# A change to a kernel

A Trainium2 kernel in Tile for eight cores. Each change is traced through the code before it is run; then its result is given, and at the end why.

## The inputs

From the reference program:

~~~python
D_MODEL = 1024
BATCH = 1
SEQ = 256
DEPTH = 2
N_A_LAYERS = DEPTH // 2
N_B_LAYERS = DEPTH - N_A_LAYERS
A_CHUNK = 128
A_GROUPS = 8
A_WIDTH = 2 * D_MODEL
A_GROUP_DIM = A_WIDTH // A_GROUPS
B_HEADS = 16
B_HEAD_DIM = D_MODEL // B_HEADS
B_BLOCK = 256
B_TOPK = 3
B_QCHUNK = 32
N_EXPERTS = 64
TOP_K = 8
N_GROUPS = 8
TOPK_GROUPS = 4
EXPERT_DIM = 256
SHARED_DIM = 256
ROUTED_SCALE = 2.5
MOE_ROW_BLOCK = 128
RMS_EPS = 1e-6
LN_EPS = 1e-5
NEG_INF = -1e30
kernel_name = 'hybrid_gmlp_moba_moe_yoco'
_drawn_inputs = setup_float32
def setup_float32(seed: int = 0) -> dict:
    key = jax.random.key(0)
    ks = jax.random.split(key, 32)
    f32 = jnp.float32
    def nrm(k, shape, s):
        return jax.random.normal(k, shape, f32) * s
    D = D_MODEL
    return {
        'x': nrm(ks[0], (BATCH, SEQ, D), 1.0),
        'c': nrm(ks[1], (BATCH, D), 1.0),
        'ada_w': nrm(ks[2], (DEPTH, D, 6 * D), 0.2 * D ** -0.5),
        'ada_b': nrm(ks[3], (DEPTH, 6 * D), 0.02),
        'norm_mix': 1.0 + nrm(ks[4], (DEPTH, D), 0.02),
        'norm_ffn': 1.0 + nrm(ks[5], (DEPTH, D), 0.02),
        'a_w_in': nrm(ks[6], (N_A_LAYERS, D, 2 * A_WIDTH), D ** -0.5),
        'a_b_in': nrm(ks[7], (N_A_LAYERS, 2 * A_WIDTH), 0.02),
        'a_ln_g': 1.0 + nrm(ks[8], (N_A_LAYERS, A_WIDTH), 0.02),
        'a_ln_b': nrm(ks[9], (N_A_LAYERS, A_WIDTH), 0.02),
        'a_w_s': nrm(ks[10], (N_A_LAYERS, A_GROUPS, A_CHUNK, A_CHUNK), 0.5 * A_CHUNK ** -0.5),
        'a_b_s': 1.0 + nrm(ks[11], (N_A_LAYERS, A_GROUPS, A_CHUNK), 0.02),
        'a_w_out': nrm(ks[12], (N_A_LAYERS, A_WIDTH, D), A_WIDTH ** -0.5),
        'kv_norm': 1.0 + nrm(ks[13], (D,), 0.02),
        'kv_ada_w': nrm(ks[14], (D, 2 * D), 0.2 * D ** -0.5),
        'kv_ada_b': nrm(ks[15], (2 * D,), 0.02),
        'kv_w_k': nrm(ks[16], (D, D), D ** -0.5),
        'kv_w_v': nrm(ks[17], (D, D), D ** -0.5),
        'b_w_q': nrm(ks[18], (N_B_LAYERS, D, D), D ** -0.5),
        'b_w_o': nrm(ks[19], (N_B_LAYERS, D, D), D ** -0.5),
        'moe_router': nrm(ks[20], (DEPTH, D, N_EXPERTS), D ** -0.5),
        'moe_bias': nrm(ks[21], (DEPTH, N_EXPERTS), 0.01),
        'moe_w_gate': nrm(ks[22], (DEPTH, N_EXPERTS, D, EXPERT_DIM), D ** -0.5),
        'moe_w_up': nrm(ks[23], (DEPTH, N_EXPERTS, D, EXPERT_DIM), D ** -0.5),
        'moe_w_down': nrm(ks[24], (DEPTH, N_EXPERTS, EXPERT_DIM, D), EXPERT_DIM ** -0.5),
        'sh_w_gate': nrm(ks[25], (DEPTH, D, SHARED_DIM), D ** -0.5),
        'sh_w_up': nrm(ks[26], (DEPTH, D, SHARED_DIM), D ** -0.5),
        'sh_w_down': nrm(ks[27], (DEPTH, SHARED_DIM, D), SHARED_DIM ** -0.5),
        'final_norm': 1.0 + nrm(ks[28], (D,), 0.02),
    }
def setup_float32(seed=0):
    import zlib
    import numpy as np
    out = dict(_drawn_inputs(seed))
    spreads = {}
    factors = {'norm_mix': 8.0,
     'norm_ffn': 3.374,
     'a_b_in': 8.0,
     'a_ln_g': 8.0,
     'a_ln_b': 8.0,
     'a_b_s': 8.0,
     'kv_norm': 8.0,
     'kv_ada_w': 3.145,
     'kv_ada_b': 8.0,
     'final_norm': 2.739}
    for name, (base, spread) in spreads.items():
        noise = np.random.default_rng([zlib.crc32(name.encode()), seed]).standard_normal(out[name].shape)
        drawn = base * np.exp(spread * noise) if base else spread * noise
        out[name] = __import__('jax').numpy.asarray(drawn.astype(out[name].dtype))
    for name, factor in factors.items():
        out[name] = (out[name] * factor).astype(out[name].dtype)
    return out
def setup_inputs():
    return {k: jnp.asarray(v).astype(jnp.bfloat16) for k, v in setup_float32(0).items()}
~~~

## The kernel

This version passes the check below.

~~~python
from contextlib import ExitStack
from concourse import mybir, bass
BF = mybir.dt.bfloat16
F16 = mybir.dt.float16
F32 = mybir.dt.float32
AF = mybir.ActivationFunctionType
ALU = mybir.AluOpType
AX = mybir.AxisListType
W = ("core_a", "core_b", "hbm")
G = [list(range(8))]
NEXP = 9
def input_shard_spec():
    return {
        "c": (None, W),
        "ada_w": (None, W, None),
        "kv_ada_w": (W, None),
        "a_ln_g": (None, W),
        "a_ln_b": (None, W),
        "a_w_s": (None, W, None, None),
        "a_b_s": (None, W, None),
        "a_w_out": (None, W, None),
        "kv_w_k": (None, W),
        "kv_w_v": (None, W),
        "b_w_q": (None, None, W),
        "b_w_o": (None, W, None),
        "moe_w_gate": (None, W, None, None),
        "moe_w_up": (None, W, None, None),
        "moe_w_down": (None, W, None, None),
        "sh_w_gate": (None, None, W),
        "sh_w_up": (None, None, W),
        "sh_w_down": (None, W, None),
    }
def kernel(tc, ins, outs):
    nc = tc.nc
    es = ExitStack()
    with es:
        cst = es.enter_context(tc.tile_pool(name="cst", bufs=1))
        exp = es.enter_context(tc.tile_pool(name="exp", bufs=NEXP))
        wk = es.enter_context(tc.tile_pool(name="wk", bufs=2))
        ps = es.enter_context(tc.tile_pool(name="ps", bufs=4, space=bass.MemoryType.PSUM))
        pacc = es.enter_context(tc.tile_pool(name="pacc", bufs=1, space=bass.MemoryType.PSUM))
        def T(shape, dt, name):
            return cst.tile(shape, dt, name=name)
        def bank(name):
            return ps.tile([128, 512], F32, name=name, tag="bk")
        def bankh(name, dt=F16):
            return ps.tile([128, 1024], dt, name=name, tag="bk")
        def accs(name):
            return [pacc.tile([128, 512], F32, name=f"{name}{i}", tag=f"acc{i}") for i in range(4)]
        adaA_d = T([128, 8, 16], F32, "adaA_d")
        adaB_d = T([128, 8, 32], F32, "adaB_d")
        adaC_d = T([128, 8, 64], F32, "adaC_d")
        bn_d = T([128, 8, 12], F32, "bn_d")
        wt_d = [T([8, 8, 32], F16, f"wt_d{l}") for l in range(2)]
        XB = T([128, 4, 2048], F16, "XB")
        XD = T([128, 1, 2048], F16, "XD")
        def xv_(t, i):
            return t[:, i, :].rearrange("p (a b) -> p a b", a=8)
        ag_d = [xv_(XB, 0), xv_(XB, 1), xv_(XB, 0)]
        rs_d = [xv_(XB, 2), xv_(XB, 3), xv_(XB, 2), xv_(XD, 0)]
        fin_d = XB[0:32].rearrange("p a b -> p (a b)").bitcast(BF).rearrange("p (r d) -> p r d", r=8)
        shared = [adaA_d, adaB_d, adaC_d, bn_d, *wt_d, XB, XD]
        cc = es.enter_context(tc.collective(replica_groups=G, shared_outs=[t[:] for t in shared], sems=14))
        es.enter_context(tc.manual_schedule())
        semi = iter(cc.sems)
        def xchg(dst, src, **kw):
            s = next(semi)
            inc = cc.remote_dma_broadcast_einops(dst, src, remote_sem=s, **kw)
            cc.wait_inc(s, inc, acquire=[dst])
        def ag(dst, src):
            xchg(dst, src, repeat="R p f -> S p R f")
        def agk(dst, src):
            xchg(dst.rearrange("p k (r t) -> p k r t", r=8), src, repeat="R p k f -> S p k R f")
        def a2a(dst, src):
            xchg(dst, src, rearrange="R p S f -> S p R f")
        SYNC = mybir.DependencyInfo(mybir.DependencyClass.Sync, mybir.DependencyReason.DATA)
        gates = []
        def gate(inst):
            gates.append(inst)
        def bulk(out, in_):
            i = nc.sync.dma_start(out=out, in_=in_)
            for g in gates:
                tc.add_manual_dep(i.ins, g.ins.name, SYNC, reason="pace")
            gates.clear()
            return i
        def warm(n, w=None):
            if n:
                p = bank(f"p_warm{len(warm_n)}")
                warm_n.append(1)
                for j in range(n):
                    nc.tensor.matmul(out=p[:, 0:128], lhsT=onesb[:], rhs=onesb[:], start=True, stop=True)
        warm_n = []
        early = [exp.tile([128, 6144], BF, name=f"early{i}", tag="ex") for i in range(2)]
        adw = exp.tile([128, 6144], BF, name="adw0", tag="ex")
        adw_src = ins["ada_w"][0]
        crow = T([1, 128], BF, "crow")
        bulk(crow[:], ins["c"][:, :])
        xt = early[0][:, 0:2048].rearrange("p (t d) -> p t d", t=2)
        xsrc = ins["x"][0].rearrange("(t p) d -> p t d", p=128)
        bulk(xt[:, 0, :], xsrc[:, 0, :])
        bulk(xt[:, 1, :], xsrc[:, 1, :])
        bulk(adw[:, 0:2048], adw_src[:, 0:2048])
        vec1 = T([128, 128], BF, "vec1")
        bulk(vec1[0:96, :], ins["ada_b"].rearrange("l (r c) -> (l r) c", c=128))
        bulk(vec1[96:112, :], ins["norm_mix"].rearrange("l (r c) -> (l r) c", c=128))
        bulk(vec1[112:128, :], ins["norm_ffn"].rearrange("l (r c) -> (l r) c", c=128))
        pid_sp = nc.sync.partition_id()
        w_in = ins["a_w_in"][0].rearrange("(k p) n -> p k n", p=128)
        winu = early[1][:, 0:2048].rearrange("p (k n) -> p k n", k=8)
        winv = early[1][:, 2048:4096].rearrange("p (k n) -> p k n", k=8)
        wout = early[1][:, 4096:6144].rearrange("p (k n) -> p k n", k=2)
        bvrow = T([1, 256], BF, "bvrow")
        bulk(winv, w_in[:, :, bass.ds(pid_sp * 256 + 2048, 256)])
        bulk(bvrow[:], ins["a_b_in"][:, bass.ds(pid_sp * 256 + 2048, 256)])
        vec2 = T([38, 128], BF, "vec2")
        wsr = T([128, 128], BF, "wsr")
        bsrow = T([1, 128], BF, "bsrow")
        Lb = T([128, 256], BF, "Lb")
        xo = T([32, 1024], BF, "xo")
        rt, mbias, shg, shu, shd = [], [], [], [], []
        for l in range(2):
            rt.append(T([128, 8, 64], BF, f"rt{l}"))
            mbias.append(T([32, 64], BF, f"mb{l}"))
            shg.append(T([128, 8, 32], BF, f"shg{l}"))
            shu.append(T([128, 8, 32], BF, f"shu{l}"))
            shd.append(T([32, 1024], BF, f"shd{l}"))
        def load_moe_small(l):
            bulk(rt[l][:], ins["moe_router"][l].rearrange("(k p) n -> p k n", p=128))
            bulk(mbias[l][:], ins["moe_bias"][l : l + 1, :].broadcast_to([32, 64]))
            bulk(shg[l][:], ins["sh_w_gate"][l].rearrange("(k p) n -> p k n", p=128))
            bulk(shu[l][:], ins["sh_w_up"][l].rearrange("(k p) n -> p k n", p=128))
            bulk(shd[l][:], ins["sh_w_down"][l])
        def load_expert(l, e):
            t = exp.tile([128, 6144], BF, name=f"ex{l}{e}", tag="ex")
            g = t[:, 0:2048].rearrange("p (k f) -> p k f", k=8)
            u = t[:, 2048:4096].rearrange("p (k f) -> p k f", k=8)
            d = t[:, 4096:6144].rearrange("p (f n) -> p f n", f=2)
            bulk(g, ins["moe_w_gate"][l, e].rearrange("(k p) f -> p k f", p=128))
            bulk(u, ins["moe_w_up"][l, e].rearrange("(k p) f -> p k f", p=128))
            bulk(d, ins["moe_w_down"][l, e].rearrange("(f p) n -> p f n", p=128))
            return g, u, d
        ident = T([128, 128], F16, "ident")
        identb = T([128, 128], BF, "identb")
        onesb = T([128, 128], BF, "onesb")
        one_row = T([1, 128], BF, "one_row")
        epsc = T([128, 1], F32, "epsc")
        mhalf = T([128, 2], F32, "mhalf")
        cmask = T([128, 128], BF, "cmask")
        sel = T([8, 8, 128], F16, "sel")
        nc.scalar.preload_act_table(AF.Gelu_apprx_tanh)
        nc.gpsimd.memset(ident[:], 0.0)
        nc.gpsimd.affine_select(out=ident[:], in_=ident[:], compare_op=ALU.not_equal, fill=1.0, base=0, pattern=[[-1, 128]], channel_multiplier=1)
        nc.vector.memset(onesb[:], 1.0)
        nc.vector.memset(one_row[:], 1.0)
        nc.vector.memset(epsc[:], 1e-6)
        nc.vector.memset(mhalf[:], -0.5)
        nc.vector.tensor_copy(out=identb[:], in_=ident[:])
        p = bank("p_c")
        nc.tensor.matmul(out=p[:, 0:1], lhsT=crow[:], rhs=one_row[:, 0:1], start=True, stop=True)
        cth = T([128, 1], F32, "cth")
        ccol = T([128, 1], F32, "ccol")
        csil = T([128, 1], F16, "csil")
        nc.vector.tensor_copy(out=ccol[:], in_=p[:, 0:1])
        nc.scalar.activation(out=cth[:], in_=ccol[:], func=AF.Tanh, scale=0.5)
        nc.vector.tensor_scalar(out=cth[:], in0=cth[:], scalar1=0.5, scalar2=0.5, op0=ALU.mult, op1=ALU.add)
        nc.vector.tensor_mul(out=csil[:], in0=cth[:], in1=ccol[:])
        warm(22)
        po = T([128, 8, 8, 32], F16, "po")
        jv = po[:].rearrange("p a b c -> p (a b c)").bitcast(BF)
        ssx = T([128, 2], F32, "ssx")
        rsx = T([128, 2], F32, "rsx")
        nc.scalar.activation(out=jv[:, 0:1024], in_=xt[:, 0, :], func=AF.Square, accum_out=ssx[:, 0:1])
        nc.vector.scalar_tensor_tensor(out=jv[:, 1024:2048], in0=xt[:, 1, :], scalar=1.0, in1=xt[:, 1, :], op0=ALU.mult, op1=ALU.mult, accum_out=ssx[:, 1:2])
        nc.vector.tensor_scalar(out=rsx[:], in0=ssx[:], scalar1=1.0 / 1024, scalar2=1e-6, op0=ALU.mult, op1=ALU.add)
        nc.gpsimd.tensor_tensor(out=rsx[:], in0=rsx[:], in1=mhalf[:], op=ALU.pow)
        def ada_part(dst_sb, wtile, c0, n, o0=0):
            p = bank(f"p_ada{c0}_{o0}")
            for j in range(n):
                nc.tensor.matmul(out=p[:, j : j + 1], lhsT=wtile[:, (c0 + j) * 128 : (c0 + j + 1) * 128], rhs=csil[:], start=True, stop=True)
            return nc.vector.tensor_copy(out=dst_sb[:, o0 : o0 + n], in_=p[:, 0:n])
        adaA_s = T([128, 16], F32, "adaA_s")
        gate(ada_part(adaA_s, adw, 0, 16))
        ag(adaA_d[:], adaA_s[:])
        bulk(winu, w_in[:, :, bass.ds(pid_sp * 256, 256)])
        bulk(wsr[:], ins["a_w_s"][0, 0])
        bulk(bsrow[:], ins["a_b_s"][0])
        bulk(Lb[:], ins["a_ln_b"][0:1, :].broadcast_to([128, 256]))
        b_in = ins["a_b_in"][0].rearrange("(r c) -> r c", c=128)
        bulk(vec2[36:38, :], b_in[bass.ds(pid_sp * 2, 2), :])
        bulk(vec2[32:34, :], ins["a_ln_g"][0].rearrange("(r c) -> r c", c=128))
        bulk(vec2[34:36, :], ins["a_ln_b"][0].rearrange("(r c) -> r c", c=128))
        bulk(vec2[0:16, :], ins["kv_ada_b"].rearrange("(r c) -> r c", c=128))
        bulk(vec2[16:24, :], ins["kv_norm"].rearrange("(r c) -> r c", c=128))
        bulk(vec2[24:32, :], ins["final_norm"].rearrange("(r c) -> r c", c=128))
        bulk(adw[:, 2048:4096], adw_src[:, 2048:4096])
        dg = T([128, 2, 128], F16, "dg")
        for t in range(2):
            nc.vector.tensor_scalar(out=dg[:, t, :], in0=ident[:], scalar1=rsx[:, t : t + 1], scalar2=None, op0=ALU.mult)
        pv1 = bankh("p_v1", BF)
        nc.tensor.transpose(out=pv1[:, 0:128], in_=vec1[:], identity=identb[:])
        vc = T([128, 166], F32, "vc")
        nc.vector.tensor_copy(out=vc[:, 0:128], in_=pv1[:, 0:128])
        V2 = 128
        px = accs("px")
        def pxv(k):
            return px[k // 2][:, (k % 2) * 256 : (k % 2) * 256 + 256]
        KO = [0, 4, 1, 5, 2, 6, 3, 7]
        for k in KO:
            for t in range(2):
                nc.tensor.matmul(out=pxv(k)[:, t * 128 : (t + 1) * 128], lhsT=xt[:, t, k * 128 : (k + 1) * 128], rhs=dg[:, t, :], start=True, stop=True)
        warm(8)
        mod = T([128, 112], F32, "mod")
        def ada_sum(dst, c0, n, parts):
            t = wk.tile([128, 64], F32, name=f"as{c0}", tag="adas")
            nc.vector.tensor_reduce(out=t[:, 0:n], in_=dst[:].rearrange("p r c -> p c r"), axis=AX.X, op=ALU.add)
            for a, b0, m in parts:
                nc.vector.tensor_add(out=mod[:, c0 + a : c0 + a + m], in0=t[:, a : a + m], in1=vc[:, b0 : b0 + m])
        ada_sum(adaA_d, 0, 16, [(0, 0, 16)])
        Amix = T([128, 8], F32, "Amix")
        nc.vector.scalar_tensor_tensor(out=Amix[:], in0=mod[:, 8:16], scalar=1.0, in1=vc[:, 96:104], op0=ALU.add, op1=ALU.mult)
        h0 = early[0][:, 2048:4096].bitcast(F16).rearrange("p (t d) -> p t d", t=8)
        for k in KO:
            if k < 4:
                nc.vector.tensor_scalar(out=h0[:, k, :], in0=pxv(k), scalar1=Amix[:, k : k + 1], scalar2=mod[:, k : k + 1], op0=ALU.mult, op1=ALU.add)
            else:
                nc.scalar.activation(out=h0[:, k, :], in_=pxv(k), func=AF.Identity, scale=Amix[:, k : k + 1], bias=mod[:, k : k + 1])
        v = T([128, 2, 256], F32, "v")
        bst = T([128, 2, 6], F32, "bst")
        pg = [bank(f"p_gv{t}") for t in range(2)]
        for i, k in enumerate(KO):
            for t in range(2):
                nc.tensor.matmul(out=pg[t][:, 0:256], lhsT=h0[:, k, t * 128 : (t + 1) * 128], rhs=winv[:, k, :], start=(i == 0), stop=False)
        for t in range(2):
            nc.tensor.matmul(out=pg[t][:, 0:256], lhsT=one_row[:], rhs=bvrow[:], start=False, stop=True)
        for t in range(2):
            nc.scalar.activation(out=v[:, t, :], in_=pg[t][:, 0:256], func=AF.Gelu_apprx_tanh)
            gb = nc.vector.bn_stats(out=bst[:, t, :], in_=v[:, t, :])
        ag(bn_d[:], bst[:].rearrange("p a b -> p (a b)"))
        gate(gb)
        bulk(wout, ins["a_w_out"][0].rearrange("(d p) n -> p d n", p=128))
        bulk(adw[:, 4096:6144], adw_src[:, 4096:6144])
        bulk(xo[:], ins["x"][0, bass.ds(pid_sp * 32, 32), :])
        load_moe_small(0)
        nc.tensor.transpose(out=pv1[:, 128:166], in_=vec2[:], identity=identb[0:38, 0:38])
        nc.vector.tensor_copy(out=vc[:, 128:166], in_=pv1[:, 128:166])
        u = T([128, 2, 256], F16, "u")
        for d in range(2):
            p = bank(f"p_gu{d}")
            for k in range(8):
                nc.tensor.matmul(out=p[:, 0:256], lhsT=winu[:, k, d * 128 : (d + 1) * 128], rhs=h0[:, k, :], start=(k == 0), stop=(k == 7))
            nc.scalar.activation(out=u[:, d, :], in_=p[:, 0:256], func=AF.Gelu_apprx_tanh, bias=vc[:, V2 + 36 + d : V2 + 37 + d])
        wT = T([128, 128], BF, "wT")
        p = bankh("p_ws", BF)
        nc.tensor.transpose(out=p[:, 0:128], in_=wsr[:], identity=identb[:])
        nc.vector.tensor_copy(out=wT[:], in_=p[:, 0:128])
        nc.gpsimd.affine_select(out=wT[:], in_=wT[:], compare_op=ALU.is_ge, fill=0.0, base=0, pattern=[[1, 128]], channel_multiplier=-1)
        Cb = T([128, 2, 128], F32, "Cb")
        p = bank("p_cb")
        for d in range(2):
            nc.tensor.matmul(out=p[:, d * 128 : (d + 1) * 128], lhsT=Lb[:, d * 128 : (d + 1) * 128], rhs=wT[:], start=True, stop=False)
            nc.tensor.matmul(out=p[:, d * 128 : (d + 1) * 128], lhsT=one_row[:], rhs=bsrow[:], start=False, stop=True)
        nc.scalar.copy(out=Cb[:].rearrange("p a b -> p (a b)"), in_=p[:, 0:256])
        nc.scalar.preload_act_table(AF.Exp)
        vn = T([128, 2, 256], F16, "vn")
        mv = T([128, 2, 2], F32, "mv")
        rs2 = T([128, 2], F32, "rs2")
        for t in range(2):
            bnc = wk.tile([128, 8, 6], F32, name=f"bnc{t}", tag="bnc")
            nc.vector.tensor_copy(out=bnc[:], in_=bn_d[:, :, t * 6 : (t + 1) * 6])
            nc.vector.bn_aggr(out=mv[:, t, :], in_=bnc[:])
        nc.vector.tensor_scalar(out=rs2[:], in0=mv[:, :, 1], scalar1=1e-5, scalar2=None, op0=ALU.add)
        nc.gpsimd.tensor_tensor(out=rs2[:], in0=rs2[:], in1=mhalf[:], op=ALU.pow)
        for t in range(2):
            nc.vector.tensor_scalar(out=vn[:, t, :], in0=v[:, t, :], scalar1=mv[:, t, 0:1], scalar2=rs2[:, t : t + 1], op0=ALU.subtract, op1=ALU.mult)
        psv = [bank(f"p_sv{d}") for d in range(2)]
        warm(10)
        for t in range(2):
            for d in range(2):
                nc.tensor.matmul(out=psv[d][:, t * 128 : (t + 1) * 128], lhsT=vn[:, t, d * 128 : (d + 1) * 128], rhs=wT[:], start=True, stop=True)
        y = T([128, 2, 256], F16, "y")
        for d in range(2):
            tmp = wk.tile([128, 2, 128], F32, name=f"svt{d}", tag="svt")
            nc.vector.scalar_tensor_tensor(
                out=tmp[:], in0=psv[d][:, 0:256].rearrange("p (a b) -> p a b", a=2), scalar=vc[:, V2 + 32 + d : V2 + 33 + d],
                in1=Cb[:, d : d + 1, :].broadcast_to([128, 2, 128]), op0=ALU.mult, op1=ALU.add)
            nc.vector.tensor_mul(out=y[:, d, :], in0=tmp[:].rearrange("p a b -> p (a b)"), in1=u[:, d, :])
        adaB_s = T([128, 32], F32, "adaB_s")
        gB = ada_part(adaB_s, adw, 16, 32)
        ag(adaB_d[:], adaB_s[:])
        def evac_gate(acc, gcol):
            last = {}
            for D in (0, 2, 1, 3, 4, 6, 5, 7):
                o = po[:, :, D, :]
                i = acc[D // 2][:, (D % 2) * 256 : (D % 2) * 256 + 256].rearrange("p (s t) -> p s t", s=8)
                if (D // 2) % 2 == 0:
                    last[0] = nc.vector.tensor_scalar(out=o, in0=i, scalar1=mod[:, gcol + D : gcol + D + 1], scalar2=None, op0=ALU.mult)
                else:
                    last[1] = nc.scalar.activation(out=o, in_=i, func=AF.Copy, scale=mod[:, gcol + D : gcol + D + 1])
            gate(last[0])
            gate(last[1])
        xT_cur = [None]
        def exchange(dst, i):
            a2a(dst, po[:].rearrange("p s k t -> p s (k t)"))
            return lambda: exchange_sum(dst, i)
        def exchange_sum(dst, i):
            p = bank(f"p_rs{i}")
            for r in range(8):
                nc.tensor.matmul(out=p[:, 0:256], lhsT=ident[:], rhs=dst[:, r, :], start=(r == 0), stop=(r == 7))
            x2 = T([128, 8, 32], F32, f"xT{i}")
            nc.vector.tensor_add(out=x2[:].rearrange("p k t -> p (k t)"), in0=p[:, 0:256], in1=xT_cur[0][:].rearrange("p k t -> p (k t)"))
            xT_cur[0] = x2
        acc = accs("acc_g")
        for d in range(2):
            for D in range(8):
                nc.tensor.matmul(out=acc[D // 2][:, (D % 2) * 256 : (D % 2) * 256 + 256], lhsT=wout[:, d, D * 128 : (D + 1) * 128], rhs=y[:, d, :], start=(d == 0 and D % 2 == 0), stop=(d == 1), skip_group_check=True)
        xT = T([128, 8, 32], F32, "xT")
        p = bankh("p_xo", BF)
        for k in range(8):
            nc.tensor.transpose(out=p[:, k * 32 : (k + 1) * 32], in_=xo[:, k * 128 : (k + 1) * 128], identity=identb[0:32, 0:32])
        ada_sum(adaB_d, 16, 32, [(0, 16, 32)])
        Affn = [T([128, 8], F32, f"Affn{l}") for l in range(2)]
        evac_gate(acc, 16)
        s0 = exchange(rs_d[0], 0)
        nc.vector.tensor_copy(out=xT[:].rearrange("p k t -> p (k t)"), in_=p[:, 0:256])
        nc.vector.scalar_tensor_tensor(out=Affn[0][:], in0=mod[:, 32:40], scalar=1.0, in1=vc[:, 112:120], op0=ALU.add, op1=ALU.mult)
        xT_cur[0] = xT
        nc.gpsimd.memset(sel[:], 0.0)
        nc.gpsimd.affine_select(out=sel[:], in_=sel[:], compare_op=ALU.not_equal, fill=1.0, base=0, pattern=[[-1, 8], [0, 128]], channel_multiplier=1)
        nc.gpsimd.memset(cmask[:], 0.0)
        nc.gpsimd.affine_select(out=cmask[:], in_=cmask[:], compare_op=ALU.is_ge, fill=-1e30, base=0, pattern=[[-1, 128]], channel_multiplier=1)
        w0 = [load_expert(0, 0)]
        def rms_bc(i):
            x = xT_cur[0]
            sq = wk.tile([128, 8, 32], BF, name=f"sq{i}", tag="sq")
            nc.vector.tensor_mul(out=sq[:], in0=x[:], in1=x[:])
            p = bank(f"p_ss{i}")
            for k in range(8):
                nc.tensor.matmul(out=p[:, 0:32], lhsT=onesb[:], rhs=sq[:, k, :], start=(k == 0), stop=(k == 7))
            rs = wk.tile([128, 32], F32, name=f"rs{i}", tag="rsr")
            nc.scalar.activation(out=rs[:], in_=p[:, 0:32], func=AF.Ln, scale=1.0 / 1024, bias=epsc[:])
            nc.scalar.activation(out=rs[:], in_=rs[:], func=AF.Exp, scale=-0.5)
            return rs
        def bck(col):
            return col.unsqueeze(2).broadcast_to([128, 8, 32])
        def norm_mod(i, A, B):
            x = xT_cur[0]
            src = x
            if A is not None:
                src = wk.tile([128, 8, 32], F32, name=f"nm{i}", tag="nm", bufs=1)
                nc.gpsimd.tensor_mul(out=src[:], in0=x[:], in1=bck(A))
            rs = rms_bc(i)
            h = T([128, 8, 32], F16, f"hn{i}")
            rb = rs[:].unsqueeze(1).broadcast_to([128, 8, 32])
            if B is None:
                gate(nc.vector.tensor_mul(out=h[:], in0=src[:], in1=rb))
                return h, None
            t2 = wk.tile([128, 8, 32], F32, name=f"nm2{i}", tag="nm2", bufs=1)
            nc.vector.tensor_mul(out=t2[:], in0=src[:], in1=rb)
            gate(nc.vector.tensor_add(out=h[:], in0=t2[:], in1=bck(B)))
            h32 = wk.tile([128, 8, 32], F32, name=f"h32{i}", tag="h32", bufs=1)
            nc.vector.tensor_add(out=h32[:], in0=t2[:], in1=bck(B))
            return h, h32
        def route(l, h32):
            pr = bank(f"p_rt{l}")
            for k in range(8):
                nc.tensor.matmul(out=pr[0:32, 0:64], lhsT=h32[:, k, :], rhs=rt32[l][:, k, :], start=(k == 0), stop=(k == 7))
            th = T([32, 64], F32, f"th{l}")
            nc.scalar.activation(out=th[:], in_=pr[0:32, 0:64], func=AF.Tanh, scale=0.5)
            c2 = T([32, 64], F32, f"c2{l}")
            s2 = T([32, 64], F32, f"s2{l}")
            nc.vector.tensor_add(out=c2[:], in0=th[:], in1=b2s[l][:])
            nc.gpsimd.tensor_scalar(out=s2[:], in0=th[:], scalar1=1.0, scalar2=None, op0=ALU.add)
            m1 = T([32, 8], F32, f"m1{l}")
            m2 = T([32, 8], F32, f"m2{l}")
            eq = T([32, 8, 8], F32, f"eq{l}")
            c2g = c2[:].rearrange("p (g e) -> p g e", e=8)
            nc.vector.tensor_reduce(out=m1[:], in_=c2g, axis=AX.X, op=ALU.max)
            nc.vector.tensor_tensor(out=eq[:], in0=c2g, in1=m1[:].unsqueeze(2).broadcast_to([32, 8, 8]), op=ALU.is_equal)
            nc.vector.scalar_tensor_tensor(out=eq[:], in0=eq[:], scalar=-1e30, in1=c2g, op0=ALU.mult, op1=ALU.add)
            nc.vector.tensor_reduce(out=m2[:], in_=eq[:], axis=AX.X, op=ALU.max)
            nc.vector.tensor_add(out=m1[:], in0=m1[:], in1=m2[:])
            Wm = T([32, 64], F32, f"Wm{l}")
            mx = T([32, 2, 8], F32, f"mx{l}")
            pen = T([32, 8], F32, f"pen{l}")
            den = T([32, 1], F32, f"den{l}")
            nc.vector.max(out=mx[:, 0, :], in_=m1[:])
            nc.vector.tensor_scalar(out=pen[:], in0=m1[:], scalar1=mx[:, 0, 3:4], scalar2=1.0, op0=ALU.is_ge, op1=ALU.subtract)
            nc.vector.scalar_tensor_tensor(out=c2g, in0=pen[:].unsqueeze(2).broadcast_to([32, 8, 8]), scalar=1e30, in1=c2g, op0=ALU.mult, op1=ALU.add)
            nc.vector.max(out=mx[:, 1, :], in_=c2[:])
            nc.vector.scalar_tensor_tensor(out=Wm[:], in0=c2[:], scalar=mx[:, 1, 7:8], in1=s2[:], op0=ALU.is_ge, op1=ALU.mult, accum_out=den[:])
            nc.vector.reciprocal(out=den[:], in_=den[:])
            Wl = T([32, 64], F16, f"Wl{l}")
            nc.vector.tensor_scalar(out=Wl[:], in0=Wm[:], scalar1=den[:], scalar2=2.5, op0=ALU.mult, op1=ALU.mult)
            return Wl
        def send_w(l, Wl):
            p = bankh(f"p_wt{l}")
            for S in range(8):
                nc.tensor.transpose(out=p[0:8, S * 32 : (S + 1) * 32], in_=Wl[:, S * 8 : (S + 1) * 8], identity=ident[0:32, 0:32])
            wts_s = T([8, 8, 32], F16, f"wts{l}")
            g = nc.vector.tensor_copy(out=wts_s[:].rearrange("p a b -> p (a b)"), in_=p[0:8, 0:256])
            a2a(wt_d[l][:], wts_s[:])
            gate(g)
            return wt_d[l][:].rearrange("p a b -> p (a b)")
        def prep_moe(l):
            nc.gpsimd.tensor_copy(out=rt32[l][:], in_=rt[l][:])
            nc.gpsimd.tensor_scalar(out=b2s[l][:], in0=mbias[l][:], scalar1=2.0, scalar2=1.0, op0=ALU.mult, op1=ALU.add)
        rt32_ = T([128, 8, 64], F32, "rt32")
        rt32 = [rt32_, rt32_]
        b2s = [T([32, 64], F32, f"b2_{l}") for l in range(2)]
        def moe(l, agd, rsd, i, wts, more1, more2):
            h, h32 = norm_mod(i, Affn[l][:], mod[:, 48 * l + 24 : 48 * l + 32])
            agk(agd, h[:])
            hv = agd
            nc.scalar.preload_act_table(AF.Silu)
            more1()
            Wl = route(l, h32)
            p = bank(f"p_sh{l}")
            for j, w in enumerate((shg[l], shu[l])):
                for k in range(8):
                    nc.tensor.matmul(out=p[0:32, j * 256 : (j + 1) * 256], lhsT=w[:, k, :], rhs=hv[:, k], start=(k == 0), stop=(k == 7))
            sga = T([32, 256], F16, f"sga{l}")
            sact = T([32, 256], F16, f"sact{l}")
            nc.scalar.activation(out=sga[:], in_=p[0:32, 0:256], func=AF.Silu)
            nc.vector.tensor_mul(out=sact[:], in0=sga[:], in1=p[0:32, 256:512])
            acc = accs(f"acc{l}")
            Wb = wk.tile([128, 8, 256], F16, name=f"Wb{l}", tag="Wb", bufs=1)
            def gu(e):
                a = wk.tile([128, 2, 256], F16, name=f"a1{l}{e}", tag="a1", bufs=3)
                for f in range(2):
                    pp = bank(f"p_gu{l}{e}{f}")
                    for j in range(2):
                        for k in range(8):
                            nc.tensor.matmul(out=pp[:, j * 256 : (j + 1) * 256], lhsT=wts[e][j][:, k, f * 128 : (f + 1) * 128], rhs=hv[:, k], start=(k == 0), stop=(k == 7))
                    sg = wk.tile([128, 256], F16, name=f"sg{l}{e}{f}", tag="sg")
                    nc.scalar.activation(out=sg[:], in_=pp[:, 0:256], func=AF.Silu)
                    nc.vector.tensor_mul(out=a[:, f, :], in0=sg[:], in1=pp[:, 256:512])
                return a
            def scale(e, a):
                nc.vector.tensor_mul(out=a[:], in0=a[:], in1=Wb[:, e : e + 1, :].broadcast_to([128, 2, 256]))
            def down(e, a):
                for D in range(8):
                    for f in range(2):
                        nc.tensor.matmul(out=acc[D // 2][:, (D % 2) * 256 : (D % 2) * 256 + 256], lhsT=wts[e][2][:, f, D * 128 : (D + 1) * 128], rhs=a[:, f, :], start=False, stop=(e == 7 and f == 1), skip_group_check=True)
            a0 = gu(0)
            WT = send_w(l, Wl)
            more2()
            for D in range(8):
                nc.tensor.matmul(out=acc[D // 2][:, (D % 2) * 256 : (D % 2) * 256 + 256], lhsT=shd[l][:, D * 128 : (D + 1) * 128], rhs=sact[:], start=(D % 2 == 0), stop=False, skip_group_check=True)
            a1 = gu(1)
            for e2 in range(4):
                p = bank(f"p_wb{l}{e2}")
                for j in range(2):
                    nc.tensor.matmul(out=p[:, j * 256 : (j + 1) * 256], lhsT=sel[:, 2 * e2 + j, :], rhs=WT, start=True, stop=True)
                o = Wb[:, 2 * e2 : 2 * e2 + 2, :].rearrange("p a b -> p (a b)")
                if e2 % 2:
                    nc.vector.tensor_copy(out=o, in_=p[:, :])
                else:
                    nc.scalar.copy(out=o, in_=p[:, :])
            scale(0, a0)
            scale(1, a1)
            down(0, a0)
            prev = a1
            for e in range(2, 8):
                nxt = gu(e)
                scale(e, nxt)
                down(e - 1, prev)
                prev = nxt
                if e == 6:
                    mid_hook(l)
            down(7, prev)
            nc.scalar.preload_act_table(AF.Exp)
            evac_gate(acc, 48 * l + 40)
            return exchange(rsd, i)
        prep_moe(0)
        s0()
        later = {}
        def more2():
            for e in range(1, 6):
                w0.append(load_expert(0, e))
            adw1 = exp.tile([128, 6144], BF, name="adw1", tag="ex")
            w0.append(load_expert(0, 6))
            w0.append(load_expert(0, 7))
            bulk(adw1[:, 0:4096], ins["ada_w"][1][:, 0:4096])
            bulk(adw1[:, 4096:6144], ins["ada_w"][1][:, 4096:6144])
            at = exp.tile([128, 6144], BF, name="attw", tag="ex")
            bulk(at[:, 0:2048], ins["kv_ada_w"][:, :])
            for j, (nm, src) in enumerate((("q", ins["b_w_q"][0]), ("k", ins["kv_w_k"]), ("v", ins["kv_w_v"]))):
                t = at[:, 2048 + j * 1024 : 3072 + j * 1024].rearrange("p (k n) -> p k n", k=8)
                bulk(t, src.rearrange("(k p) n -> p k n", p=128))
                later[nm] = t
            bulk(at[:, 5120:6144], ins["b_w_o"][0])
            later["o"] = at[:, 5120:6144]
            later["kv"] = at[:, 0:2048]
            later["ada"] = adw1
            load_moe_small(1)
        Aq = T([128, 8], F32, "Aq")
        Akv = T([128, 8], F32, "Akv")
        B16 = T([128, 16], F16, "B16")
        qb = T([128, 3], F32, "qb")
        wf = {nm: T([128, 8, 128], F16, f"wf{nm}") for nm in "qkv"}
        def mid_hook(l):
            if l:
                return
            adaC_s = T([128, 64], F32, "adaC_s")
            ada_part(adaC_s, later["ada"], 0, 48)
            ada_part(adaC_s, later["kv"], 0, 16, 48)
            ag(adaC_d[:], adaC_s[:])
            ada_sum(adaC_d, 48, 64, [(0, 48, 48), (48, V2, 16)])
            nc.vector.scalar_tensor_tensor(out=Affn[1][:], in0=mod[:, 80:88], scalar=1.0, in1=vc[:, 120:128], op0=ALU.add, op1=ALU.mult)
            nc.vector.scalar_tensor_tensor(out=Aq[:], in0=mod[:, 56:64], scalar=1.0, in1=vc[:, 104:112], op0=ALU.add, op1=ALU.mult)
            nc.vector.scalar_tensor_tensor(out=Akv[:], in0=mod[:, 104:112], scalar=1.0, in1=vc[:, V2 + 16 : V2 + 24], op0=ALU.add, op1=ALU.mult)
            nc.vector.tensor_copy(out=B16[:, 0:8], in_=mod[:, 48:56])
            nc.vector.tensor_copy(out=B16[:, 8:16], in_=mod[:, 96:104])
            for nm, A in (("q", Aq), ("k", Akv), ("v", Akv)):
                nc.gpsimd.tensor_mul(out=wf[nm][:], in0=later[nm], in1=A[:].unsqueeze(2).broadcast_to([128, 8, 128]))
            prep_moe(1)
        s1 = moe(0, ag_d[0], rs_d[1], 1, w0, lambda: None, more2)
        gates_keep = list(gates)
        w1 = [load_expert(1, e) for e in range(8)]
        p = bank("p_qb")
        for j, (nm, b0) in enumerate((("q", 0), ("k", 8), ("v", 8))):
            for k in range(8):
                nc.tensor.matmul(out=p[:, j : j + 1], lhsT=later[nm][:, k, :], rhs=B16[:, b0 + k : b0 + k + 1], start=(k == 0), stop=(k == 7))
        nc.vector.tensor_copy(out=qb[:], in_=p[:, 0:3])
        s1()
        xnn, _ = norm_mod(2, None, None)
        agk(ag_d[1], xnn[:])
        gates.clear()
        xv = ag_d[1]
        qk = {}
        for j, nm in enumerate(("q", "k")):
            p = bank(f"p_{nm}")
            for k in range(8):
                nc.tensor.matmul(out=p[:, 0:256], lhsT=wf[nm][:, k, :], rhs=xv[:, k], start=(k == 0), stop=(k == 7))
            t = T([128, 256], F16, f"{nm}T")
            if j:
                nc.scalar.activation(out=t[:], in_=p[:, 0:256], func=AF.Identity, bias=qb[:, j : j + 1])
            else:
                nc.vector.tensor_scalar(out=t[:], in0=p[:, 0:256], scalar1=qb[:, j : j + 1], scalar2=None, op0=ALU.add)
            qk[nm] = t
        vt = T([128, 2, 128], F16, "vt")
        p = bank("p_vt")
        for t in range(2):
            for k in range(8):
                nc.tensor.matmul(out=p[:, t * 128 : (t + 1) * 128], lhsT=xv[:, k, 128 * t : 128 * t + 128], rhs=wf["v"][:, k, :], start=(k == 0), stop=(k == 7))
        pacc_a = accs("att")
        nmx = T([128, 4], F32, "nmx")
        den = T([128, 4], F32, "dens")
        combos = [(0, 0), (1, 0), (0, 1), (1, 1)]
        Ps, PTs = {}, {}
        for c, (hh, qt) in enumerate(combos):
            n = 128 * (qt + 1)
            sl = slice(hh * 64, hh * 64 + 64)
            pS = pacc_a[c]
            nc.tensor.matmul(out=pS[:, 0:n], lhsT=qk["q"][sl, qt * 128 : (qt + 1) * 128], rhs=qk["k"][sl, 0:n], start=True, stop=False, skip_group_check=True)
            nc.tensor.matmul(out=pS[:, n - 128 : n], lhsT=identb[:], rhs=cmask[:], start=False, stop=True, skip_group_check=True)
            nc.vector.tensor_reduce(out=nmx[:, c : c + 1], in_=pS[:, 0:n], axis=AX.X, op=ALU.max)
            nc.vector.tensor_scalar(out=nmx[:, c : c + 1], in0=nmx[:, c : c + 1], scalar1=-0.125, scalar2=None, op0=ALU.mult)
            P = wk.tile([128, 256], F16, name=f"P{c}", tag="P", bufs=4)
            nc.scalar.activation(out=P[:, 0:n], in_=pS[:, 0:n], func=AF.Exp, scale=0.125, bias=nmx[:, c : c + 1], accum_out=den[:, c : c + 1])
            Ps[c] = P
        nc.scalar.copy(out=vt[:].rearrange("p a b -> p (a b)"), in_=p[:, 0:256])
        po_o = bank("p_oT")
        for c, (hh, qt) in enumerate(combos):
            n = 128 * (qt + 1)
            P = Ps[c]
            nc.vector.reciprocal(out=den[:, c : c + 1], in_=den[:, c : c + 1])
            nc.vector.tensor_scalar(out=P[:, 0:n], in0=P[:, 0:n], scalar1=den[:, c : c + 1], scalar2=None, op0=ALU.mult)
            pt = bankh(f"p_pt{c}")
            for j in range(qt + 1):
                nc.tensor.transpose(out=pt[:, j * 128 : (j + 1) * 128], in_=P[:, j * 128 : (j + 1) * 128], identity=ident[:])
            PT = wk.tile([128, 256], F16, name=f"PT{c}", tag="PT", bufs=4)
            if c % 2:
                nc.scalar.copy(out=PT[:, 0:n], in_=pt[:, 0:n])
            else:
                nc.vector.tensor_copy(out=PT[:, 0:n], in_=pt[:, 0:n])
            PTs[c] = PT
        for c, (hh, qt) in enumerate(combos):
            sl = slice(hh * 64, hh * 64 + 64)
            for j in range(qt + 1):
                nc.tensor.matmul(out=po_o[sl, qt * 128 : (qt + 1) * 128], lhsT=vt[:, j, sl], rhs=PTs[c][:, j * 128 : (j + 1) * 128], start=(j == 0), stop=(j == qt), skip_group_check=True)
        oT = T([128, 256], F16, "oT")
        nc.vector.tensor_scalar(out=oT[:], in0=po_o[:, 0:256], scalar1=qb[:, 2:3], scalar2=None, op0=ALU.add)
        acc = accs("acc_o")
        for D in range(8):
            nc.tensor.matmul(out=acc[D // 2][:, (D % 2) * 256 : (D % 2) * 256 + 256], lhsT=later["o"][:, D * 128 : (D + 1) * 128], rhs=oT[:], start=True, stop=True)
        evac_gate(acc, 48 + 16)
        gates.clear()
        exchange(rs_d[2], 2)()
        s3 = moe(1, ag_d[2], rs_d[3], 3, w1, gates.clear, gates.clear)
        gates.clear()
        s3()
        o, _ = norm_mod(4, vc[:, V2 + 24 : V2 + 32], None)
        p = bankh("p_fin")
        for k in range(8):
            nc.tensor.transpose(out=p[0:32, k * 128 : (k + 1) * 128], in_=o[:, k, :], identity=ident[:])
        ob = T([32, 1024], BF, "ob")
        nc.vector.tensor_copy(out=ob[:], in_=p[0:32, :])
        ag(fin_d, ob[:])
        nc.sync.dma_start(out=outs[0][0].rearrange("(r p) d -> p r d", p=32), in_=fin_d)
~~~

## The check

Each version is built for the chip and then run in the instruction-level simulator with its race detector on. The run must end, and the outputs must be finite and agree with the reference within bounds. A version can fail by a data race, a semaphore race, a deadlock, NaN or inf, wrong values, a read of memory that it has not written, or a refusal by the build. The simulator fills memory that was never written with NaN and refuses most reads of bytes that still belong to an earlier tile. Tile gives a tile its slot at its first write; tiles of one tag take their slots in the order in which the code first writes them, while other ready work may be reordered; a deadlock over slots is found when the kernel is built.

## Change 1, to the kernel above

~~~diff
--- before.py
+++ after.py
@@ -130,15 +130,40 @@
             bulk(shg[l][:], ins["sh_w_gate"][l].rearrange("(k p) n -> p k n", p=128))
             bulk(shu[l][:], ins["sh_w_up"][l].rearrange("(k p) n -> p k n", p=128))
             bulk(shd[l][:], ins["sh_w_down"][l])
-        def load_expert(l, e):
-            t = exp.tile([128, 6144], BF, name=f"ex{l}{e}", tag="ex")
-            g = t[:, 0:2048].rearrange("p (k f) -> p k f", k=8)
-            u = t[:, 2048:4096].rearrange("p (k f) -> p k f", k=8)
-            d = t[:, 4096:6144].rearrange("p (f n) -> p f n", f=2)
-            bulk(g, ins["moe_w_gate"][l, e].rearrange("(k p) f -> p k f", p=128))
-            bulk(u, ins["moe_w_up"][l, e].rearrange("(k p) f -> p k f", p=128))
-            bulk(d, ins["moe_w_down"][l, e].rearrange("(f p) n -> p f n", p=128))
-            return g, u, d
+        later = {}
+        wts = [[], []]
+        def stream():
+            for l in range(2):
+                for e in range(8):
+                    if l == 0 and e == 5:
+                        adw1 = exp.tile([128, 6144], BF, name="adw1", tag="ex")
+                        later["ada"] = adw1
+                    t = exp.tile([128, 6144], BF, name=f"ex{l}{e}", tag="ex")
+                    g = t[:, 0:2048].rearrange("p (k f) -> p k f", k=8)
+                    u = t[:, 2048:4096].rearrange("p (k f) -> p k f", k=8)
+                    d = t[:, 4096:6144].rearrange("p (f n) -> p f n", f=2)
+                    wts[l].append((g, u, d))
+                    yield bulk(g, ins["moe_w_gate"][l, e].rearrange("(k p) f -> p k f", p=128))
+                    yield bulk(u, ins["moe_w_up"][l, e].rearrange("(k p) f -> p k f", p=128))
+                    yield bulk(d, ins["moe_w_down"][l, e].rearrange("(f p) n -> p f n", p=128))
+                if l == 0:
+                    yield bulk(adw1[:, 0:2048], ins["ada_w"][1][:, 0:2048])
+                    yield bulk(adw1[:, 2048:4096], ins["ada_w"][1][:, 2048:4096])
+                    yield bulk(adw1[:, 4096:6144], ins["ada_w"][1][:, 4096:6144])
+                    at = exp.tile([128, 6144], BF, name="attw", tag="ex")
+                    later["kv"] = at[:, 0:2048]
+                    yield bulk(at[:, 0:2048], ins["kv_ada_w"][:, :])
+                    for j, (nm, src) in enumerate((("q", ins["b_w_q"][0]), ("k", ins["kv_w_k"]), ("v", ins["kv_w_v"]))):
+                        t = at[:, 2048 + j * 1024 : 3072 + j * 1024].rearrange("p (k n) -> p k n", k=8)
+                        later[nm] = t
+                        yield bulk(t, src.rearrange("(k p) n -> p k n", p=128))
+                    later["o"] = at[:, 5120:6144]
+                    load_moe_small(1)
+                    yield bulk(at[:, 5120:6144], ins["b_w_o"][0])
+        st = stream()
+        def feed(n):
+            for _ in range(n):
+                next(st, None)
         ident = T([128, 128], F16, "ident")
         identb = T([128, 128], BF, "identb")
         onesb = T([128, 128], BF, "onesb")
@@ -164,7 +189,7 @@
         nc.scalar.activation(out=cth[:], in_=ccol[:], func=AF.Tanh, scale=0.5)
         nc.vector.tensor_scalar(out=cth[:], in0=cth[:], scalar1=0.5, scalar2=0.5, op0=ALU.mult, op1=ALU.add)
         nc.vector.tensor_mul(out=csil[:], in0=cth[:], in1=ccol[:])
-        warm(22)
+        warm(30)
         po = T([128, 8, 8, 32], F16, "po")
         jv = po[:].rearrange("p a b c -> p (a b c)").bitcast(BF)
         ssx = T([128, 2], F32, "ssx")
@@ -208,7 +233,6 @@
         for k in KO:
             for t in range(2):
                 nc.tensor.matmul(out=pxv(k)[:, t * 128 : (t + 1) * 128], lhsT=xt[:, t, k * 128 : (k + 1) * 128], rhs=dg[:, t, :], start=True, stop=True)
-        warm(8)
         mod = T([128, 112], F32, "mod")
         def ada_sum(dst, c0, n, parts):
             t = wk.tile([128, 64], F32, name=f"as{c0}", tag="adas")
@@ -237,10 +261,11 @@
             gb = nc.vector.bn_stats(out=bst[:, t, :], in_=v[:, t, :])
         ag(bn_d[:], bst[:].rearrange("p a b -> p (a b)"))
         gate(gb)
+        bulk(adw[:, 4096:6144], adw_src[:, 4096:6144])
         bulk(wout, ins["a_w_out"][0].rearrange("(d p) n -> p d n", p=128))
-        bulk(adw[:, 4096:6144], adw_src[:, 4096:6144])
         bulk(xo[:], ins["x"][0, bass.ds(pid_sp * 32, 32), :])
         load_moe_small(0)
+        feed(2)
         nc.tensor.transpose(out=pv1[:, 128:166], in_=vec2[:], identity=identb[0:38, 0:38])
         nc.vector.tensor_copy(out=vc[:, 128:166], in_=pv1[:, 128:166])
         u = T([128, 2, 256], F16, "u")
@@ -260,14 +285,12 @@
             nc.tensor.matmul(out=p[:, d * 128 : (d + 1) * 128], lhsT=Lb[:, d * 128 : (d + 1) * 128], rhs=wT[:], start=True, stop=False)
             nc.tensor.matmul(out=p[:, d * 128 : (d + 1) * 128], lhsT=one_row[:], rhs=bsrow[:], start=False, stop=True)
         nc.scalar.copy(out=Cb[:].rearrange("p a b -> p (a b)"), in_=p[:, 0:256])
-        nc.scalar.preload_act_table(AF.Exp)
+        nc.scalar.preload_act_table_set("natural_log_exp_and_others")
         vn = T([128, 2, 256], F16, "vn")
         mv = T([128, 2, 2], F32, "mv")
         rs2 = T([128, 2], F32, "rs2")
         for t in range(2):
-            bnc = wk.tile([128, 8, 6], F32, name=f"bnc{t}", tag="bnc")
-            nc.vector.tensor_copy(out=bnc[:], in_=bn_d[:, :, t * 6 : (t + 1) * 6])
-            nc.vector.bn_aggr(out=mv[:, t, :], in_=bnc[:])
+            nc.vector.bn_aggr(out=mv[:, t, :], in_=bn_d[:, :, t * 6 : (t + 1) * 6])
         nc.vector.tensor_scalar(out=rs2[:], in0=mv[:, :, 1], scalar1=1e-5, scalar2=None, op0=ALU.add)
         nc.gpsimd.tensor_tensor(out=rs2[:], in0=rs2[:], in1=mhalf[:], op=ALU.pow)
         for t in range(2):
@@ -301,14 +324,19 @@
         xT_cur = [None]
         def exchange(dst, i):
             a2a(dst, po[:].rearrange("p s k t -> p s (k t)"))
-            return lambda: exchange_sum(dst, i)
-        def exchange_sum(dst, i):
-            p = bank(f"p_rs{i}")
-            for r in range(8):
-                nc.tensor.matmul(out=p[:, 0:256], lhsT=ident[:], rhs=dst[:, r, :], start=(r == 0), stop=(r == 7))
-            x2 = T([128, 8, 32], F32, f"xT{i}")
-            nc.vector.tensor_add(out=x2[:].rearrange("p k t -> p (k t)"), in0=p[:, 0:256], in1=xT_cur[0][:].rearrange("p k t -> p (k t)"))
-            xT_cur[0] = x2
+            def total():
+                p = bank(f"p_rs{i}")
+                nc.tensor.matmul(out=p[:, 0:256], lhsT=ident32[:], rhs=xT_cur[0][:].rearrange("p k t -> p (k t)"), start=True, stop=False)
+                for r in range(8):
+                    nc.tensor.matmul(out=p[:, 0:256], lhsT=ident[:], rhs=dst[:, r, :], start=False, stop=(r == 7))
+                x2 = T([128, 8, 32], F32, f"xT{i}")
+                nc.vector.tensor_copy(out=x2[:].rearrange("p k t -> p (k t)"), in_=p[:, 0:256])
+                xT_cur[0] = x2
+                xps[0] = p
+            return total
+        xps = [None]
+        ident32 = T([128, 128], F32, "ident32")
+        nc.vector.tensor_copy(out=ident32[:], in_=ident[:])
         acc = accs("acc_g")
         for d in range(2):
             for D in range(8):
@@ -328,11 +356,11 @@
         nc.gpsimd.affine_select(out=sel[:], in_=sel[:], compare_op=ALU.not_equal, fill=1.0, base=0, pattern=[[-1, 8], [0, 128]], channel_multiplier=1)
         nc.gpsimd.memset(cmask[:], 0.0)
         nc.gpsimd.affine_select(out=cmask[:], in_=cmask[:], compare_op=ALU.is_ge, fill=-1e30, base=0, pattern=[[-1, 128]], channel_multiplier=1)
-        w0 = [load_expert(0, 0)]
+        feed(4)
         def rms_bc(i):
             x = xT_cur[0]
             sq = wk.tile([128, 8, 32], BF, name=f"sq{i}", tag="sq")
-            nc.vector.tensor_mul(out=sq[:], in0=x[:], in1=x[:])
+            nc.scalar.activation(out=sq[:].rearrange("p k t -> p (k t)"), in_=xps[0][:, 0:256], func=AF.Square)
             p = bank(f"p_ss{i}")
             for k in range(8):
                 nc.tensor.matmul(out=p[:, 0:32], lhsT=onesb[:], rhs=sq[:, k, :], start=(k == 0), stop=(k == 7))
@@ -407,7 +435,7 @@
         rt32_ = T([128, 8, 64], F32, "rt32")
         rt32 = [rt32_, rt32_]
         b2s = [T([32, 64], F32, f"b2_{l}") for l in range(2)]
-        def moe(l, agd, rsd, i, wts, more1, more2):
+        def moe(l, agd, rsd, i, more1, more2):
             h, h32 = norm_mod(i, Affn[l][:], mod[:, 48 * l + 24 : 48 * l + 32])
             agk(agd, h[:])
             hv = agd
@@ -430,7 +458,7 @@
                     pp = bank(f"p_gu{l}{e}{f}")
                     for j in range(2):
                         for k in range(8):
-                            nc.tensor.matmul(out=pp[:, j * 256 : (j + 1) * 256], lhsT=wts[e][j][:, k, f * 128 : (f + 1) * 128], rhs=hv[:, k], start=(k == 0), stop=(k == 7))
+                            nc.tensor.matmul(out=pp[:, j * 256 : (j + 1) * 256], lhsT=wts[l][e][j][:, k, f * 128 : (f + 1) * 128], rhs=hv[:, k], start=(k == 0), stop=(k == 7))
                     sg = wk.tile([128, 256], F16, name=f"sg{l}{e}{f}", tag="sg")
                     nc.scalar.activation(out=sg[:], in_=pp[:, 0:256], func=AF.Silu)
                     nc.vector.tensor_mul(out=a[:, f, :], in0=sg[:], in1=pp[:, 256:512])
@@ -440,7 +468,7 @@
             def down(e, a):
                 for D in range(8):
                     for f in range(2):
-                        nc.tensor.matmul(out=acc[D // 2][:, (D % 2) * 256 : (D % 2) * 256 + 256], lhsT=wts[e][2][:, f, D * 128 : (D + 1) * 128], rhs=a[:, f, :], start=False, stop=(e == 7 and f == 1), skip_group_check=True)
+                        nc.tensor.matmul(out=acc[D // 2][:, (D % 2) * 256 : (D % 2) * 256 + 256], lhsT=wts[l][e][2][:, f, D * 128 : (D + 1) * 128], rhs=a[:, f, :], start=False, stop=(e == 7 and f == 1), skip_group_check=True)
             a0 = gu(0)
             WT = send_w(l, Wl)
             more2()
@@ -468,31 +496,11 @@
                 if e == 6:
                     mid_hook(l)
             down(7, prev)
-            nc.scalar.preload_act_table(AF.Exp)
+            nc.scalar.preload_act_table_set("natural_log_exp_and_others")
             evac_gate(acc, 48 * l + 40)
             return exchange(rsd, i)
         prep_moe(0)
         s0()
-        later = {}
-        def more2():
-            for e in range(1, 6):
-                w0.append(load_expert(0, e))
-            adw1 = exp.tile([128, 6144], BF, name="adw1", tag="ex")
-            w0.append(load_expert(0, 6))
-            w0.append(load_expert(0, 7))
-            bulk(adw1[:, 0:4096], ins["ada_w"][1][:, 0:4096])
-            bulk(adw1[:, 4096:6144], ins["ada_w"][1][:, 4096:6144])
-            at = exp.tile([128, 6144], BF, name="attw", tag="ex")
-            bulk(at[:, 0:2048], ins["kv_ada_w"][:, :])
-            for j, (nm, src) in enumerate((("q", ins["b_w_q"][0]), ("k", ins["kv_w_k"]), ("v", ins["kv_w_v"]))):
-                t = at[:, 2048 + j * 1024 : 3072 + j * 1024].rearrange("p (k n) -> p k n", k=8)
-                bulk(t, src.rearrange("(k p) n -> p k n", p=128))
-                later[nm] = t
-            bulk(at[:, 5120:6144], ins["b_w_o"][0])
-            later["o"] = at[:, 5120:6144]
-            later["kv"] = at[:, 0:2048]
-            later["ada"] = adw1
-            load_moe_small(1)
         Aq = T([128, 8], F32, "Aq")
         Akv = T([128, 8], F32, "Akv")
         B16 = T([128, 16], F16, "B16")
@@ -514,9 +522,8 @@
             for nm, A in (("q", Aq), ("k", Akv), ("v", Akv)):
                 nc.gpsimd.tensor_mul(out=wf[nm][:], in0=later[nm], in1=A[:].unsqueeze(2).broadcast_to([128, 8, 128]))
             prep_moe(1)
-        s1 = moe(0, ag_d[0], rs_d[1], 1, w0, lambda: None, more2)
-        gates_keep = list(gates)
-        w1 = [load_expert(1, e) for e in range(8)]
+        s1 = moe(0, ag_d[0], rs_d[1], 1, lambda: feed(4), lambda: feed(24 - 10 + 8))
+        feed(100)
         p = bank("p_qb")
         for j, (nm, b0) in enumerate((("q", 0), ("k", 8), ("v", 8))):
             for k in range(8):
@@ -587,7 +594,7 @@
         evac_gate(acc, 48 + 16)
         gates.clear()
         exchange(rs_d[2], 2)()
-        s3 = moe(1, ag_d[2], rs_d[3], 3, w1, gates.clear, gates.clear)
+        s3 = moe(1, ag_d[2], rs_d[3], 3, gates.clear, gates.clear)
         gates.clear()
         s3()
         o, _ = norm_mod(4, vc[:, V2 + 24 : V2 + 32], None)
~~~

### Trace

1. The diff, in its order.
   - `load_expert` becomes the generator `stream()`, with `feed(n)`. It touches tag `ex` (9 slots) and the names `later`, `wts`, `adw1`, `attw`.
   - `warm(22)` becomes `warm(30)` and `warm(8)` goes: tag `bk`.
   - The `adw[:, 4096:6144]` load moves before `wout`; `feed(2)` is added.
   - `preload_act_table(AF.Exp)` becomes a named set, in two places.
   - `bn_aggr` reads `bn_d` directly; tag `bnc` goes.
   - `exchange_sum` becomes the closure `total`, with an `ident32` matmul and `xps`.
   - `feed(4)` replaces the load of expert 0; `rms_bc` squares on ScalarE from PSUM.
   - `moe` loses `wts`; `more1` and `more2` call `feed`; `w1` becomes `feed(100)`.

2. Feed counts. Layer 0 yields 8×3 = 24 expert loads, 3 for `adw1`, 1 for kv, 3 for q/k/v and 1 for o: 32.
   - `feed(2)` issues g00, u00.
   - `feed(4)` issues d00, g01, u01, d01.
   - `more1` issues g02, u02, d02, g03.
   - `more2` feeds 24-10+8 = 22: u03 first, the 32nd yield `b_w_o` last.

   The total is 2+4+4+22 = 32. `load_moe_small(1)` runs inside the 32nd `next`, before its yield, so it is issued. `feed(100)` issues the 24 loads of layer 1, and `next(st, None)` then returns None harmlessly.

3. Is anything read before it is loaded? `gu(0)` runs before `more2` and needs g00, u00, both issued. `gu(1)` needs expert 1, issued in `feed(4)`. `gu(7)` needs expert 7, issued in `more2`. `mid_hook(0)` at e == 6 reads `later["ada"]`, `later["kv"]` and q/k/v, all set in `more2`, and `prep_moe(1)` reads `rt[1]`, `mbias[1]`, also loaded there. Layer 1 reads `wts[1][e]` after `feed(100)`. `later["o"]` is set before the 32nd yield. `wts` inside `gu` and `down` is now the outer list; nothing rebinds it, `wts_s` being another name. The read side closes.

4. Slots of `ex`, by first write: early0, early1, adw0, ex00 to ex05 make nine. `adw1` is declared before ex05, but its first write follows ex07. So ex06 takes early0's slot, ex07 early1's, `adw1` adw0's, `attw` ex00's.
   - Could the SP queue block for ever? early0's last readers are the `h0` matmuls, early1's the `wout` matmuls, adw0's the `ada_part(adaB_s, ...)` matmuls; all precede `more2`.
   - `attw` waits for `down(0)`. That needs `Wb`, hence `WT`, whose exchange is issued before `more2`, and `gu(1)`, whose weights are earlier on the queue. `down(0)` does not need anything behind `attw`.
   - Layer 1: ex10 takes ex01's slot, ex13 ex04's. Their readers precede `feed(100)`.

   No cycle.

5. Gates. `gate(gb)` is now consumed by the `adw` load instead of `wout`. The `evac_gate` pair is consumed by d00 in `feed(4)`. The gate on `h` is consumed by g02 in `more1`, and that of `send_w` by u03. Each gating instruction precedes its DMA in the code, and none needs that DMA or a later one: `send_w`'s copy needs `Wl`, which needs `rt32`, loaded long before. After `moe(0)` the evacuation gates are consumed by g10. The moved `adw` load writes columns 4096:6144, which no earlier instruction reads; `wout` writes early1 columns 4096:6144, apart from `winu` and `winv`. Closed.

6. `warm(30)` writes one bank 30 times with start and stop set, columns 0:128, and no one reads it. Names come from `len(warm_n)`: now p_warm0 and p_warm1. `onesb` is set before. Removing `warm(8)` only frees a bank earlier; `px` lies in the `acc` tags. Closed.

7. `bn_aggr` on `bn_d[:, :, t*6:(t+1)*6]`: shape [128, 8, 6], steps 12 and 1 in fp32, partitions from dim 0, in SBUF. The values are the same 48 that `bnc` held. `bn_d` is written once, by `ag(bn_d[:], ...)`, whose `acquire=[dst]` guards the removed copy and the new read alike; both are on VectorE. The removed tile had no other reader. The Trainium skill does not say that this instruction needs a contiguous input; a builder check on that would be unseen, and remains a small risk.

8. `total()`. Is the fp32 matmul legal? `ident32` and `xT` are both fp32, moving width 256, output 256 fp32 columns, 1 KiB of one bank. fp32 pairs are already used in `route` (`h32`, `rt32`). `start=True` is on this first matmul only; the eight others add with `start=False` and the last stops. So p = x + the sum over r, which equals the old addition up to rounding. PSUM accumulates in fp32, and the Trainium skill states that a first matmul clears the bits of its bank and later ones add. No other group shares that bank.

9. Who writes `ident32` and `xT_cur[0]`? `nc.vector.tensor_copy(out=ident32[:], in_=ident[:])` precedes `s0()`, and `ident` is never rewritten. `xT_cur[0] = xT` and the copy from `p_xo` also precede `s0()`. Later calls use the `x2` of the call before. The name `p` in `total` is local. Closed.

10. `rms_bc` reads `xps[0][:, 0:256]`. Could the bank be reused first? Each `total` is followed at once by `norm_mod`: `s0` by `moe(0)`, `s1` by `norm_mod(2)`, exchange 2 by `moe(1)`, `s3` by `norm_mod(4)`. Between them no `bank` is taken, since `p_qb` precedes `s1()`. The tile is still live; its release follows the Square. `p_ss` then takes another slot of the four, with no other holder pending.

11. Is there a collision? VectorE copies `p_rs` to `x2` while ScalarE may square the same bank, and no data ties the two. The Trainium skill's PSUM page counts reads against reads of one bank and quadrant as a collision. Tile's bank tracking serializes any same-bank pair of two engines within a tensor, and `p` is one tile, so the two reads are ordered. `tc.manual_schedule()` sets instruction order; nothing printed removes the dependency tracking that every other PSUM hand-over here uses. Closed by `in_=xps[0][:, 0:256]` naming that same tile.

12. Square gives BF [128, 256] onto `sq` flattened, contiguous; ScalarE may read fp32 PSUM. Tables: Ln and Exp share `natural_log_exp_and_others`, as the Trainium skill's ScalarE page states, and a load is placed before any activation that lacks its set. The preload follows both Gelu uses of `u`, and in `moe` follows the last Silu. Whether `preload_act_table_set` exists under that name is unseen.

13. Space, per partition. `exp` 110592; shared tensors 25472; early rows and `xo` 4352; MoE small loads 8448; constants about 3340; the gMLP tiles about 12440; `xT` family 5120; route, `hn`, `wf`, the rest about 21500; `wk` 19584. The sum is about 210870 bytes, about 211230 with small tiles padded to 32, against about 208 KiB. The change adds 512 for `ident32` and drops 2×192 = 384 of `bnc`: net +128, about 211360. About 1600 bytes remain.

14. Exchanges: adaA, bn, adaB, rs0, h0, wt0, adaC, rs1, h1, rs2, h2, wt1, rs3, fin: 14, as `sems=14`. Their order is unchanged. `rs_d[2]` reuses XB row 2, last read in `total` 0. A peer sends rs2 only after receiving h1 from every core, and each core's h1 depends on its `total` 1, hence `total` 0. Closed.

15. Weighing. Feed counts, slots, gates and exchanges close. The riskiest new access is ScalarE's Square of the bank that VectorE copies; it closes on Tile's same-tile bank ordering. What remains is unseen builder behaviour over the strided `bn_aggr` input and the named table preload. The forecast is a pass.

Verdict before the run: it passes the check (chance of passing: 87 in 100).

### Result

The version passed the check.

## Why change 1 passed

A near version read memory that it had not written, or went out of bounds:

~~~text
concourse.bass_interp.WorkerFailure: Worker process crashed during simulation: 2 (exit code 1), 3 (exit code 1), 4 (exit code 1), 5 (exit code 1)
Worker 2 raised RuntimeError: Attempt to read data for sbuf tensor rt1_149 (id: 30) accessed memory that's uninitialized
(The other workers' errors are in this exception's `raised`, and on stderr.)
~~~

From that version to this one:

~~~diff
--- before.py
+++ after.py
@@ -159,6 +159,6 @@
                         yield bulk(t, src.rearrange("(k p) n -> p k n", p=128))
                     later["o"] = at[:, 5120:6144]
+                    load_moe_small(1)
                     yield bulk(at[:, 5120:6144], ins["b_w_o"][0])
-                    load_moe_small(1)
         st = stream()
         def feed(n):
~~~

The easiest place to break was `load_moe_small(1)`, which now sits inside a generator and runs only when a `next` reaches it. Before `mid_hook(0)`, the code feeds 2 + 4 + 4 + 22 = 32 items. Layer 0 holds 24 expert loads, 3 for `adw1`, 1 for `kv_ada_w`, 3 for q, k and v, and 1 for `b_w_o`, which is exactly 32.

A generator stops at its yield. Here `load_moe_small(1)` stands before `yield bulk(at[:, 5120:6144], ins["b_w_o"][0])`, so the 32nd `next` issues it inside `more2`. That is ahead of `prep_moe(1)`, which runs at `e == 6`.

In the near version the call stood after that yield. The 32nd `next` stopped short of it, and only `feed(100)`, after `moe(0)`, would have run it. `nc.gpsimd.tensor_copy(out=rt32[l][:], in_=rt[l][:])` then came first in the code, with no earlier write to depend on. The message names `rt1_149` as uninitialized. It prints no instruction, but this copy is the only reader of `rt[1]`.

The rule comes from the code and the message: in straight code like this, the data dependency that Tile draws for a read can only point at a write already issued in the code, and a yield withholds all that follows it.

The trace in hindsight. Steps 2 and 3 decided it: the count of 32, the remark that `load_moe_small(1)` "runs inside the 32nd `next`, before its yield", and `prep_moe(1)` reading what was "also loaded there". Recounted, 32 holds, as do the 14 exchanges and the nine first slots. One detail of step 4 is false: it lists early0, early1, adw0 "by first write", but `bulk(adw[:, 0:2048], adw_src[:, 0:2048])` stands before `bulk(winv, ...)`, so adw0 is written before early1, and in rotation ex07 would follow adw0 and `adw1` would follow early1. The conclusion stands, since the readers of all three tiles come before `more2`.

The result settles the doubts of steps 7 and 12 for the build and simulator: the strided `bn_aggr` input and `preload_act_table_set` are accepted. It also shows that the tile sizes of step 13 fit. Step 11 relied on Tile's same-bank ordering between VectorE's copy and ScalarE's Square; the simulator reported no conflict, and a chip was not run.

To carry over. When loads move into a generator fed by counts, count the yields up to each first reader, and check whether any unyielded load stands before or after the last yield reached.
